# A change to a kernel

A Trainium2 kernel in raw Bass. Each change is traced through the code before it is run; then its result is given, and at the end why.

## The inputs

From the reference program:

~~~python
D_MODEL = 1024
BATCH = 1
SEQ = 1024
DEPTH = 2
DEC_BATCH = 8
DEC_SEQ = 4
PAST_LEN = 8192
PAGE_SIZE = 128
N_EVEN = (DEPTH + 1) // 2
N_ODD = DEPTH // 2
EPS = 1e-6
A_CH = 256
A_CONV = 31
B_HEAD_DIM = 64
B_HPG = 4
B_WINDOWS = (128, 512, 2048)
B_DILATIONS = (1, 4, 16)
B_GROUPS = 3
B_HEADS = B_GROUPS * B_HPG
B_SUB_WINDOW = 128
B_BLOCK = 128
N_BUCKETS = 32
MAX_DISTANCE = 2048
C_CH = 512
C_CONV = 3
D_CH = 512
D_GROUPS = 4
D_GROUP_CH = D_CH // D_GROUPS
D_CHUNK = 128
FFN_HIDDEN = -(-8 * D_MODEL // (3 * 256)) * 256
E_IN = 2 * A_CH + 3 * B_HEADS * B_HEAD_DIM
E_OUT_IN = A_CH + B_HPG * B_HEAD_DIM
O_IN = 3 * C_CH + 2 * D_CH
O_OUT_IN = C_CH + D_CH
kernel_name = "hybrid_confconv_dilattn_shortconv_gmlp_step"
~~~

The reference program's inputs, by name, type and shape:

~~~text
x_prompt: float32 [1, 1024, 1024]
x_sample: float32 [8, 4, 1024]
c_prompt: float32 [1, 1024]
c_sample: float32 [8, 1024]
state_a_conv: float32 [1, 8, 30, 256]
cache_b_kv0: float32 [1, 8, 128, 2, 4, 64]
cache_b_kv1: float32 [1, 8, 512, 2, 4, 64]
cache_b_kv2: float32 [1, 8, 2048, 2, 4, 64]
state_c_conv: float32 [1, 8, 2, 512]
rel_bias_table: float32 [32, 12]
ada_w: float32 [2, 1024, 6144]
ada_b: float32 [2, 6144]
norm_mix_g: float32 [2, 1024]
norm_ffn_g: float32 [2, 1024]
ffn_w_gate_up: float32 [2, 1024, 5632]
ffn_w_down: float32 [2, 2816, 1024]
final_norm_g: float32 [1024]
e_w_in: float32 [1, 1024, 2816]
a_conv_w: float32 [1, 31, 256]
a_conv_b: float32 [1, 256]
a_ln_g: float32 [1, 256]
a_ln_b: float32 [1, 256]
e_w_out: float32 [1, 512, 1024]
o_w_in: float32 [1, 1024, 2560]
c_conv_w: float32 [1, 3, 512]
c_conv_b: float32 [1, 512]
d_ln_g: float32 [1, 512]
d_ln_b: float32 [1, 512]
d_spatial_w: float32 [1, 4, 128, 128]
d_spatial_b: float32 [1, 4, 128]
o_w_out: float32 [1, 1024, 1024]
~~~

## The kernel

This version passes the check below. Parts that the changes do not touch are left out, as marked.

~~~python
from contextlib import ExitStack
from dataclasses import dataclass
import numpy as np
import concourse.bass as bass
from concourse import mybir
F32 = mybir.dt.float32
F32R = mybir.dt.float32r
ALU = mybir.AluOpType
ACT = mybir.ActivationFunctionType
AX_X = mybir.AxisListType.X
P = 128
D_MODEL = 1024
KT = D_MODEL // P
SEQ = 1024
NB, NS = 8, 4
S_TOK = NB * NS
TOK = SEQ + S_TOK
# ... lines 18 to 23 left out
C_CONV = 3
FFN = 2816
GROUPS = FFN // 256
N_BUCKETS, MAX_DISTANCE = 32, 2048
EPS = 1e-6
MASKED = -1e30
# ... lines 30 to 35 stand in the diff
    n = np.maximum(np.asarray(dist, dtype=np.int64), 0)
# ... lines 37 to 40 left out
def shape_constants():
    ident = np.eye(P, dtype=np.float32)
    rel = 255 - np.arange(REL)
    ok = (rel >= 0) & (rel <= P)
    prompt = np.zeros((N_BUCKETS + 1, 3, REL), np.float32)
# ... lines 46 to 48 left out
    onehot = np.zeros((N_BUCKETS, 6, 160), np.float32)
    mask = np.zeros((P, 3, 160), np.float32)
    steps = np.zeros((P, NS), np.float32)
# ... lines 52 to 57 left out
        onehot[t5_bucket(dist), s, np.arange(160)] = 1.0
    for g in (1, 2):
        dist = np.concatenate([(P - j) * DILATIONS[g], np.zeros(S_TOK, np.int64)])
        onehot[t5_bucket(dist), 3 + g, np.arange(160)] = 1.0
    mask[:, 0, :P] = np.where(j[None, :] >= row_s[:, None], 0.0, MASKED)
# ... lines 63 to 73 stand in the diff
    weights: str = ""
    col: int = 0
    role: str = ""
    layer: int = 0
    gate: int = 0
    src: str = ""
    slot: int = 0
# ... lines 81 to 86 stand in the diff
    nt: int = 0
    taps: tuple = ()
    k: int = 0
    k_tiles: list = None
    vec: int = 0
    c: int = 0
    ext: int = 0
    rel: int = 0
    rels: int = 0
    x: int = 0
    v: int = 0
    new: int = 0
    qk: object = None
    tr: dict = None
    pv: object = None
    kt: int = 0
    rows: int = 0
    tp: int = 0
    tn: int = 0
    tok: int = 0
    out: int = 0
# ... lines 108 to 144 stand in the diff
        for j, role in enumerate("qkv"):
            dense("project", "e_w_in", 2 + 3 * j + g, role=role, g=g)
# ... lines 147 to 168 stand in the diff
                      tp=take("misc"), tn=take("misc"), pv=take("big")))
    items.append(Item("combine", big=take("big", 2)))
    dense("down", "e_w_out", 1, layer=0, gate=2, src="mid", slot=1, ready=2)
# ... lines 172 to 178 stand in the diff
    norm(1, 0)
    items.append(Item("c_load"))
# ... lines 181 to 196 left out
    for j in range(2):
        dense("down", "o_w_out", 2 + j, layer=1, gate=2, src="h", slot=j, ready=5 + j)
# ... lines 199 to 216 stand in the diff
    base = (nc.sbuf_base + 31) // 32 * 32
    top = [base]
    TILE4 = TOK * 4
    def region(nbytes):
        top[0] += nbytes
        return top[0] - nbytes
# ... lines 223 to 229 stand in the diff
    def keep(name, shape, dt=F32):
        size = (int(np.prod(shape[1:])) * 4 + 31) // 32 * 32
        small[0] += size
        return at(name, small[0] - size, shape, dt)
# ... lines 234 to 238 left out
    w_raw = [at(f"w_raw{s}", R_W + 8192 * s, [P, 2048]) for s in range(NRAW)]
    w_hi = [at(f"w_hi{s}", R_W + 8192 * (2 + s), [P, 2048], F32R) for s in range(2)]
    w_lo = [at(f"w_lo{s}", R_W + 8192 * (4 + s), [P, 2048], F32R) for s in range(2)]
    tmp = at("tmp", R_T, [P, 4, TOK])
# ... lines 243 to 250 stand in the diff
    q_new = at("q_new", small[0] - 2048, [P, 3, 2, S_TOK])
    k_new = at("k_new", small[0] - 2048 + 768, [P, 3, 2, S_TOK])
# ... lines 253 to 259 left out
    x_tok = at("x_tok", R_MH, [P, 8, D_MODEL])
    xs_tok = at("xs_tok", R_T, [S_TOK, D_MODEL])
# ... lines 262 to 268 left out
    oh_s = at("oh_s", R_HH + 12800, [N_BUCKETS, 6, 160])
    mask_s = at("mask_s", R_HH + 16640, [P, 3, 160])
# ... lines 271 to 276 stand in the diff
    conv_a = at("conv_a", R_MH + 2 * TILE4, [P, 2, TOK])
# ... lines 278 to 296 left out
    den_s = at("den_s", R_T + 14848, [P, 4])
# ... lines 298 to 304 stand in the diff
    wsT = at("wsT", R_ML + 2 * TILE4 + 2048, [P, 4, P])
# ... lines 306 to 317 left out
    with ExitStack() as ctx:
        ps = ctx.enter_context(nc.psum_tensor("ps", [P, 8, 512], F32))
        def big(t):
            return ps[:, 3 * (t % 2):3 * (t % 2) + 3, :]
        def misc(q):
            return ps[:, 6 + q % 2, :]
        def sem(name):
            return ctx.enter_context(nc.semaphore(name))
        in_loaded, x_loaded, tabs_loaded = sem("in_loaded"), sem("x_loaded"), sem("tabs_loaded")
        raw_loaded = [sem(f"raw_loaded{s}") for s in range(NRAW)]
        w_hi_done, w_lo_done = sem("w_hi_done"), sem("w_lo_done")
        x_done = sem("x_done")
        big_ready, misc_ready = sem("big_ready"), sem("misc_ready")
        big_free = [sem(f"big_free{s}") for s in range(2)]
        misc_free = [sem(f"misc_free{s}") for s in range(2)]
        act_link, dve_link, pool_link = sem("act_link"), sem("dve_link"), sem("pool_link")
        c_silu, consts_made, tab_made, rel_made = sem("c_silu"), sem("consts_made"), sem("tab_made"), sem("rel_made")
        rel_stored, x_stored, x_back = sem("rel_stored"), sem("x_stored"), sem("x_back")
# ... lines 336 to 344 left out
        bias_loaded, bias_fixed, k_stored, kv_stored = (
            sem("bias_loaded"), sem("bias_fixed"), sem("k_stored"), sem("kv_stored"))
# ... lines 347 to 356 left out
        def big_evacuated(e, t):
            e.wait_ge(big_free[t % 2], t // 2 + 1)
        def misc_evacuated(e, q):
            e.wait_ge(misc_free[q % 2], q // 2 + 1)
        def in_blocks(dst, tile, do):
            do(dst[:, 0:2 * BLK].rearrange("p (b n) -> p b n", b=2), tile[:, 0:2, 0:BLK])
# ... lines 363 to 381 stand in the diff
        def steps(i, first, per_turn):
            return first if i is None else i * per_turn + first
# ... lines 384 to 396 left out
        def _(sp):
            def as_project(w):
                return w.rearrange("p (k n) -> p k n", k=KT)
            def as_down(w):
# ... lines 401 to 412 stand in the diff
                row = 0
                for name in names:
# ... lines 415 to 420 left out
                    sp.dma_start(vrow[row:row + k, set_, :], flat.rearrange("(r n) -> r n", n=P)).then_inc(in_loaded, 16)
# ... lines 422 to 450 stand in the diff
                                    .then_inc(raw_loaded[r % NRAW], 16)
                            else:
# ... lines 453 to 459 stand in the diff
                        kv, b = divmod(c, NB)
                        if 3 <= c < NB + 3:
                            sp.wait_ge(misc_ready, smp.kt + 5 * (c - 3) + 5)
                        elif c >= NB + 3:
                            sp.wait_ge(v_used, c - 3 - NB + 1)
# ... lines 465 to 490 left out
        def _(act):
            link = [0]
            def own(ins):
                link[0] += 1
# ... lines 495 to 525 stand in the diff
                        act.activation(tmp[:, 2, :] if k == 0 else nt[:, k, :], x[:, k, :], ACT.Square).then_inc(sq_made, 1)
# ... lines 527 to 538 left out
                    if it.kind == "final":
                        for m in range(1, 9, 2):
                            t = it.out + m
                            act.wait_ge(big_ready, t + 1)
# ... lines 543 to 549 stand in the diff
                        if it.role == "a_gate":
# ... lines 551 to 571 left out
                        elif it.role == "c_out":
# ... lines 573 to 579 stand in the diff
                        act.wait_ge(misc_ready, it.misc + m + 1)
                        act.activation(st_out[0:n, m:m + w // 256, :].rearrange("p a n -> p (a n)"),
                                       misc(it.misc + m)[0:n, 0:w], ACT.Copy).then_inc(misc_free[(it.misc + m) % 2], 1)
# ... lines 583 to 612 left out
                elif it.kind == "attend":
                    g = it.g
                    def store(j):
# ... lines 616 to 624 left out
                        else:
# ... lines 626 to 632 stand in the diff
                            act.wait_ge(misc_ready, it.tr[j] + 1)
                            act.activation(pt[:, j % 2, 0:w], misc(it.tr[j])[:, 0:w], ACT.Copy)\
                                .then_inc(misc_free[it.tr[j] % 2], 1)
# ... lines 636 to 645 left out
                elif it.kind == "ln":
                    nt_, C, first = it.nt, it.nt * P, 0 if it.which == "a" else 2
# ... lines 648 to 686 left out
                elif it.kind == "ffn":
                    first = 2 * GROUPS * it.layer
# ... lines 689 to 701 left out
                    with act.Fori(0, PAIRS) as i:
                        for k in range(2):
                            v0 = u + 2 + 3 * k
# ... lines 705 to 711 stand in the diff
                        act.wait_ge(cst_stored, 32)
# ... lines 713 to 733 left out
        def _(dve):
            link = [0]
            def own(ins):
                link[0] += 1
                ins.then_inc(dve_link, 1)
                dve.wait_ge(dve_link, link[0])
# ... lines 740 to 749 left out
            def low(dst, hi, src):
                return dve.tensor_tensor(dst, src, hi.bitcast(F32), ALU.subtract)
            for it in plan:
                if it.kind == "setup":
# ... lines 754 to 756 left out
                    dve.memset(acc_s, 0.0).then_inc(consts_made, 1)
# ... lines 758 to 774 stand in the diff
                        dve.tensor_copy(rel_rep[:, n, 0:REL], misc(q)[:, 0:REL]).then_inc(misc_free[q % 2], 1)
                    for n in range(2):
# ... lines 777 to 782 left out
                        if n == 1:
# ... lines 784 to 790 stand in the diff
                    dve.tensor_tensor(mod[:, 6 * layer + cb // 4, 2 * (cb % 4):2 * (cb % 4) + 2, :],
                                      misc(it.misc)[:, 0:18].rearrange("p (m c) -> p m c", m=2),
                                      vecs[:, col:col + 2].unsqueeze(2).to_broadcast([P, 2, 9]), ALU.add)\
                        .then_inc(misc_free[it.misc % 2], 1)
                elif it.kind in ("norm", "final"):
# ... lines 796 to 801 left out
# ... lines 802 to 810 stand in the diff
                    big_evacuated(dve, it.big)
# ... lines 812 to 819 stand in the diff
# ... lines 820 to 885 left out
                elif it.kind in ("conv", "c_conv"):
# ... lines 887 to 901 left out
                    for k in taps:
                        for m in range(2):
                            w = vecs[:, w0 + width * k + col + m:w0 + width * k + col + m + 1]
                            for sample in range(2):
# ... lines 906 to 911 left out
                                else:
                                    dve.wait_ge(done, before - 4 + 2 * m + sample + 1)
                                    ins = dve.scalar_tensor_tensor(dst, src, w, dst, ALU.mult, ALU.add)
                                ins.then_inc(done, 1)
                        before += 4
                elif it.kind == "tokens":
# ... lines 918 to 921 left out
                    for sb in range(8):
                        q = it.v + sb
                        dve.wait_ge(misc_ready, q + 1)
                        dve.tensor_copy(v_tok[:, sb, :], misc(q)[:, 0:256]).then_inc(misc_free[q % 2], 1)
                    dve.wait_ge(misc_ready, it.new + 1)
                    dve.tensor_copy(kv_rows.rearrange("p k c -> p (k c)"), misc(it.new)[0:S_TOK, :])\
# ... lines 928 to 939 stand in the diff
                            s = sc[:, i % 2, 0:2 * nk].rearrange("p (h k) -> p h k", h=2)
                            dve.wait_ge(misc_ready, q + 1)
                            ins = dve.tensor_tensor(s, misc(q)[:, 0:2 * nk].rearrange("p (h k) -> p h k", h=2),
                                                    bias[:, 2 * a:2 * a + 2, 256 - nk:256], ALU.add)
                            ins.then_inc(misc_free[q % 2], 1)
                            misc_evacuated(dve, q)
# ... lines 946 to 952 stand in the diff
                elif it.kind == "ln":
                    C, first = it.nt * P, 0 if it.which == "a" else 2
# ... lines 955 to 962 left out
                    for m in range(1, it.nt):
                        ins = dve.tensor_tensor(s, v[:, 0, :] if m == 1 else s, v[:, m, :], ALU.add)
# ... lines 965 to 968 left out
                    for m in range(it.nt):
                        ins = dve.scalar_tensor_tensor(blocks(v[:, m, :]), big(it.big)[:, :, 0:BLK], -float(D_MODEL // C),
# ... lines 971 to 1034 left out
                elif it.kind == "combine":
                    rows = nat.rearrange("p g n a c -> p g (n a) c")
                    C = comb
# ... lines 1038 to 1040 left out
                    for g in range(3):
                        ins = dve.tensor_tensor(C[:, 1 + g], C[:, 0], rows[:, g, :, 130:132], ALU.subtract)
# ... lines 1043 to 1140 left out
        def _(pool):
            link = [0]
            def own(ins):
                link[0] += 1
                ins.then_inc(pool_link, 1)
                pool.wait_ge(pool_link, link[0])
# ... lines 1147 to 1153 stand in the diff
                pool.wait_ge(w_lo_done, splits[0])
# ... lines 1155 to 1162 left out
            for it in plan:
                if it.kind == "setup":
                    pool.dma_start(tab, A["rel_bias_table"]).then_inc(tabs_loaded, 16)
                    pool.dma_start(oh_p, A["rel_prompt"]).then_inc(tabs_loaded, 16)
                    pool.dma_start(oh_s, A["rel_sample"]).then_inc(tabs_loaded, 16)
                    pool.dma_start(mask_s, A["mask_sample"]).then_inc(tabs_loaded, 16)
# ... lines 1169 to 1176 stand in the diff
# ... lines 1177 to 1181 left out
# ... lines 1182 to 1188 stand in the diff
                    pool.wait_ge(scales_made, n + 1)
                    for k in range(KT + 1):
# ... lines 1191 to 1196 left out
                        if k:
                            pool.wait_ge(nhi_made, 8 * n + k)
# ... lines 1199 to 1205 stand in the diff
                        moved[0] += 1
                elif it.kind == "tokens":
# ... lines 1208 to 1213 left out
                    pool.dma_start(bias, src).then_inc(bias_loaded, 16)
                    if g == 2:
                        pool.wait_ge(bias_loaded, 48)
                        splits_done()
                        pool.memset(bias[64:128, :, 128:192], MASKED).then_inc(bias_fixed, 1)
                elif it.kind == "x_back":
# ... lines 1220 to 1225 stand in the diff
                elif it.kind == "sample":
                    pool.wait_ge(big_ready, by_role["v", 2].big + 2)
# ... lines 1228 to 1238 left out
                elif it.kind == "ffn":
                    u = it.unit
                    split_lo(u + 1)
                    split_lo(u + 2)
# ... lines 1243 to 1249 stand in the diff
                elif it.kind == "d_load":
                    pool.wait_ge(big_ready, by_role["d_v", 0].big + 1)
                    pool.dma_start(ws_raw, A["d_spatial_w"][0].rearrange("g i j -> i g j")).then_inc(d_loaded, 16)
# ... lines 1253 to 1262 left out
        def _(pe):
            def big_slot(t, i=None):
                if t >= 2:
                    pe.wait_ge(big_free[t % 2], steps(i, t // 2, 12))
            def misc_slot(q):
                if q >= 2:
                    pe.wait_ge(misc_free[q % 2], q // 2)
# ... lines 1270 to 1280 left out
            def project(u, t, i=None, first=None):
                pe.wait_ge(w_lo_done, steps(i, u + 1, 6))
                halves = [w[u % 2].rearrange("p (k n) -> p k n", k=KT) for w in (w_hi, w_lo)]
# ... lines 1284 to 1286 left out
            def down(u, t, x_hi, x_lo, i=None):
                pe.wait_ge(w_lo_done, steps(i, u + 1, 6))
                halves = [w[u % 2].rearrange("p (k n) -> p k n", k=2) for w in (w_hi, w_lo)]
                for m in range(KT):
                    dense_tile(t + m, 2, lambda s, k: halves[s][:, k, m * P:m * P + P], x_hi, x_lo, i)
            def mean(t, src):
                big_slot(t)
                for b in range(3):
                    mm = pe.matmul(big(t)[:, b, 0:BLK], mean_w, src[:, b * BLK:b * BLK + BLK], start=True, stop=True)
# ... lines 1296 to 1302 stand in the diff
                        mm = pe.transpose(misc(it.vec)[:, col:col + n], vrow[0:n, set_, :], ident[0:n, 0:n])
# ... lines 1304 to 1311 left out
                    for m in range(2):
                        for half in range(2):
                            at_ = 240 * m + 120 * half
# ... lines 1315 to 1328 stand in the diff
                        misc_slot(q)
                        pe.matmul(misc(q)[:, 0:REL], tab_b[:, n, :], oh_p[:, n // HPG, :], start=True, stop=True)\
                            .then_inc(misc_ready, 1)
                    for n in range(2):
                        q = it.rels + n
                        misc_slot(q)
                        for s in range(3):
                            mm = pe.matmul(misc(q)[:, 160 * s:160 * s + 160],
                                           tab_s[:, max(0, 3 * n + s - 3)].rearrange("k h t -> k (h t)"),
# ... lines 1338 to 1351 stand in the diff
                    mean(it.big, tmp[:, 2, :])
                    if it.kind == "final":
                        pe.wait_ge(y_scaled, KT)
# ... lines 1355 to 1384 left out
                elif it.kind == "tokens":
# ... lines 1386 to 1399 left out
                    for n, sb in enumerate(it.k_tiles):
                        misc_slot(it.k + n)
                        for m in range(2):
                            mm = pe.transpose(misc(it.k + n)[:, m * P:m * P + P], qkv[:, 2 + m, sb * P:sb * P + P], ident)
# ... lines 1404 to 1410 stand in the diff
                            for h in range(2):
# ... lines 1412 to 1418 left out
                        if 0 <= i - 1 < 16:
                            j, n, q = i - 1, key_tiles(g, (i - 1) // 2), it.tr[i - 1]
                            pe.wait_ge(exp_done, 16 * g + j + 1)
                            misc_slot(q)
# ... lines 1423 to 1429 stand in the diff
                            misc_slot(q)
# ... lines 1431 to 1586 left out
    arrays, A, O = {}, {}, {}
# ... lines 1588 to 1590 left out
        A[name] = nc.dram_tensor(f"in_{name}", a.shape, mybir.dt.from_np(a.dtype), kind="ExternalInput").ap()
# ... lines 1592 to 1596 left out
~~~

## The check

Each version is built for the chip and then run in the instruction-level simulator with its race detector on. The run must end, and the outputs must be finite and agree with the reference within bounds. A version can fail by a data race, a semaphore race, a deadlock, NaN or inf, wrong values, a read of memory that it has not written, or a refusal by the build. The simulator fills memory that was never written with NaN and refuses most reads of bytes that still belong to an earlier tile.

## Change 1, to the kernel above

~~~diff
--- before.py
+++ after.py
@@ -30,6 +30,7 @@
 REL = 383
 EXT_A = A_CONV - 1
 EXT_C = C_CONV - 1
+ADA_UNITS = 2 * 6 * D_MODEL // 256
 V_ADA, V_MIX, V_FFN, V_FIN, V_AW, V_AB, V_ALG, V_ALB, V_CW, V_CB, V_DLG, V_DLB, V_ALL = (
     0, 96, 112, 128, 136, 198, 200, 202, 204, 216, 220, 224, 228)
 def t5_bucket(dist):
@@ -63,11 +64,11 @@
     mask[:, 0, P:] = np.where((col_b[None] == row_b[:, None]) & (col_s[None] <= row_s[:, None]), 0.0, MASKED)
     own = (col_b[None] == row_b[:, None]) & (col_s[None] == row_s[:, None])
     mask[:, 1:, P:] = np.where(own, 0.0, MASKED)[:, None]
-    return {"ident": ident, "rel_prompt": prompt, "rel_sample": onehot, "mask_sample": mask, "row_step": steps}
+    return {"ident": ident, "rel_prompt": prompt, "rel_sample": onehot, "mask_sample": mask, "row_step": steps,
+            "pair_sum": np.tile(np.eye(9, dtype=np.float32), (2, 1))}
 @dataclass(eq=False)
 class Item:
     kind: str
-    raw: int = None
     unit: int = None
     big: int = None
     misc: int = None
@@ -81,6 +82,7 @@
     ready: int = 0
     first: int = None
     g: int = None
+    i: int = 0
     j: int = None
     n: int = 0
     which: object = 0
@@ -108,37 +110,37 @@
 def key_tiles(g, sb):
     return 2 if (g == 0 and sb > 0) or (g == 1 and sb % 2 == 1) else 1
 def make_plan():
-    n = {"raw": 0, "unit": 0, "big": 0, "misc": 0, "norm": 0}
+    n = {"unit": 0, "big": 0, "misc": 0, "norm": 0}
     def take(what, count=1):
         n[what] += count
         return n[what] - count
     items = []
-    ada_next = [0]
-    waiting = []
-    def load_waiting():
-        while waiting:
-            waiting.pop(0).raw = take("raw")
-    def ada(count):
-        for _ in range(count):
-            if ada_next[0] < 48:
-                items.append(Item("ada", k=ada_next[0], raw=None, misc=take("misc")))
-                waiting.append(items[-1])
-                ada_next[0] += 1
+    ada_units, ada_open = [], []
+    def ada_out():
+        while ada_open:
+            items.append(Item("ada_out", k=ada_open.pop().k, misc=take("misc")))
+    def ada():
+        ada_out()
+        if len(ada_units) < ADA_UNITS:
+            ada_units.append(Item("ada", k=len(ada_units), unit=take("unit"), misc=take("misc")))
+            ada_open.append(ada_units[-1])
+            items.append(ada_units[-1])
     def dense(kind, weights, col, **kw):
-        items.append(Item(kind, weights=weights, col=col, raw=take("raw"), unit=take("unit"),
+        items.append(Item(kind, weights=weights, col=col, unit=take("unit"),
                           big=take("big", 2 if kind == "project" else 8), **kw))
-        load_waiting()
-    items.append(Item("setup", vec=take("misc"), c=take("misc"), ext=take("misc"), rel=take("misc", 12),
-                      rels=take("misc", 2), x=take("big", KT)))
-    ada(8)
-    load_waiting()
+    items.append(Item("setup", vec=take("misc"), c=take("misc"), ext=take("misc")))
+    for k in range(KT):
+        ada()
+        items.append(Item("x_in", k=k, x=take("big")))
+    ada_out()
+    items.append(Item("rel", rel=take("misc", 12), rels=take("misc", 2)))
     def norm(layer, which):
         items.append(Item("norm", layer=layer, which=which, n=take("norm"), big=take("big")))
     norm(0, 0)
     dense("project", "e_w_in", 1, role="a_gate", first=0)
-    ada(4)
+    ada()
     dense("project", "e_w_in", 0, role="a_lin")
-    ada(4)
+    ada()
     items.append(Item("a_state", misc=take("misc", 2)))
     tap = 0
     for g in range(3):
@@ -147,22 +149,26 @@
             if tap < A_CONV:
                 items.append(Item("conv", taps=(tap, min(A_CONV, tap + 4))))
                 tap += 4
-            ada(4)
+            ada()
         k_tiles = {0: [7], 1: [1, 3, 5, 7], 2: list(range(8))}[g]
         items.append(Item("tokens", g=g, v=take("misc", 8), new=take("misc"), k_tiles=k_tiles,
                           k=take("misc", len(k_tiles))))
         if g == 2:
             items.append(Item("ln", which="a", nt=2, big=take("big", 2)))
         qk, tr, pv = {}, {}, {}
-        for i in range(16 + 2):
+        for i in range(16 + 3):
+            if i % 2 == 0:
+                ada()
             if i < 16:
                 qk[i] = take("misc")
             if 0 <= i - 1 < 16:
                 tr[i - 1] = take("misc")
             if 0 <= i - 2 < 16:
                 pv[i - 2] = take("misc")
-        items.append(Item("attend", g=g, qk=qk, tr=tr, pv=pv))
-    ada(48)
+            items.append(Item("attend", g=g, i=i, qk=qk, tr=tr, pv=pv))
+    while len(ada_units) < ADA_UNITS:
+        ada()
+    ada_out()
     items.append(Item("x_back"))
     dense("down", "e_w_out", 0, layer=0, gate=2, src="mid", slot=0, ready=1)
     items.append(Item("sample", new=take("misc"), qk=take("big"), kt=take("misc", 8 * 5), rows=take("misc"),
@@ -172,7 +178,7 @@
     items.append(Item("gate_sample", layer=0, gate=2))
     def ffn(layer):
         norm(layer, 1)
-        items.append(Item("ffn", layer=layer, first=n["norm"] - 1, raw=take("raw", 3 * GROUPS),
+        items.append(Item("ffn", layer=layer, first=n["norm"] - 1,
                           unit=take("unit", 3 * GROUPS), big=take("big", 12 * GROUPS)))
         items.append(Item("gate_sample", layer=layer, gate=5))
     ffn(0)
@@ -199,18 +205,9 @@
     items.append(Item("gate_sample", layer=1, gate=2))
     ffn(1)
     items.append(Item("final", n=take("norm"), big=take("big"), out=take("big", 9)))
-    user = {}
-    for it in items:
-        if it.kind == "ada":
-            user[it.raw] = ("misc", it.misc)
-        elif it.kind in ("project", "down"):
-            user[it.raw] = ("unit", it.unit)
-        elif it.kind == "ffn":
-            for i in range(3 * GROUPS):
-                user[it.raw + i] = ("unit", it.unit + i)
-    return items, user, n
+    return items
 def build_trunk(nc: bass.Bass, A: dict, O: dict):
-    plan, raw_user, totals = make_plan()
+    plan = make_plan()
     NRAW = 2
     def align(n):
         return (n + 31) // 32 * 32
@@ -223,7 +220,7 @@
     R_X, R_HH, R_HL = region(KT * TILE4), region(KT * TILE4), region(KT * TILE4)
     R_MH, R_ML = region(4 * TILE4), region(4 * TILE4)
     R_W = region(6 * 8192)
-    R_T = region(17152)
+    R_T = region(KT * TILE4 // 2)
     def at(name, off, shape, dt=F32):
         return nc.alloc_sbuf_tensor_at(name, shape, dt, offset=off)[:]
     small = [top[0]]
@@ -243,8 +240,10 @@
     ident = keep("ident_sb", [P, P])
     mean_w = keep("mean_w", [P, P])
     eps = keep("eps", [P, 1])
+    pair_sum = keep("pair_sum_sb", [18, 9])
     vecs = keep("vecs", [P, V_ALL])
-    csT = keep("csT", [P, KT, 9])
+    cs = keep("cs", [P, KT, 2, 9], F32R)
+    small_cs = small[0] - 576
     mod = keep("mod", [P, 12, KT, 9])
     acc_s = keep("acc_s", [P, KT, S_TOK])
     new_qk = keep("new_qk", [P, 512])
@@ -271,6 +270,7 @@
     row_step = at("row_step", R_HH + 18560, [P, NS])
     bias_s0 = at("bias_s0", R_HH + 18592, [P, 3, 160])
     tab_s = at("tab_s", R_HH + 20512, [N_BUCKETS, 3, HPG, S_TOK])
+    ada_rows = [at("ada_rows0", R_HH + 25600, [18, 256]), at("ada_rows1", R_X + 32768, [18, 256])]
     rel_rep = at("rel_rep", R_HL, [P, 12, 384])
     qkv = at("qkv", R_X, [P, 6, SEQ])
     v_tok = at("v_tok", R_X + 24576, [P, 8, 256])
@@ -298,7 +298,7 @@
     nat = at("nat", R_HL, [P, 3, 8, 2, 132])
     comb = at("comb", R_HL + 25344, [P, 8, 16, 2])
     cext_p = at("cext_p", R_T + 2 * TILE4, [P, 2, EXT_C + SEQ])
-    cext_s = at("cext_s", R_T + 2 * TILE4 + align(2 * (EXT_C + SEQ) * 4), [P, 2, NB, EXT_C + NS])
+    cext_s = at("cext_s", small_cs, [P, 2, NB, EXT_C + NS])
     u_fm = at("u_fm", R_MH, [P, 4, TOK])
     ln_t = at("ln_t", R_ML, [P, 2, TOK])
     ws_raw = at("ws_raw", R_ML + 2 * TILE4, [P, 4, P])
@@ -363,19 +363,22 @@
             return do(dst[:, 2 * BLK:TOK], tile[:, 2, 0:BLK])
         def blocks(ap):
             return ap.rearrange("p (b n) -> p b n", b=3)
-        unit_raw, unit_big = {}, {}
+        unit_end = {}
         for it in plan:
-            if it.kind in ("project", "down"):
-                unit_raw[it.unit], unit_big[it.unit] = it.raw, it.big
+            if it.kind == "ada":
+                unit_end[it.unit] = (misc_ready, it.misc + 1)
+            elif it.kind in ("project", "down"):
+                unit_end[it.unit] = (big_ready, it.big + (2 if it.kind == "project" else 8))
             elif it.kind == "ffn":
-                for n in range(3 * GROUPS):
-                    unit_raw[it.unit + n] = it.raw + n
-                unit_big[it.unit], unit_big[it.unit + 1] = it.big, it.big + 2
+                unit_end[it.unit], unit_end[it.unit + 1] = (big_ready, it.big + 2), (big_ready, it.big + 4)
                 for g in range(1, GROUPS + 1):
-                    for n, t in enumerate((0, 2, 4) if g < GROUPS else (0,)):
-                        unit_big[it.unit + 3 * g - 1 + n] = it.big + 4 + 12 * (g - 1) + t
+                    for n, t in enumerate((2, 4, 12) if g < GROUPS else (8,)):
+                        unit_end[it.unit + 3 * g - 1 + n] = (big_ready, it.big + 4 + 12 * (g - 1) + t)
         attends = [it for it in plan if it.kind == "attend"]
         dense_items = [it for it in plan if it.kind in ("project", "down")]
+        ada_outs = [it for it in plan if it.kind == "ada_out"]
+        x_tiles = [it.x for it in plan if it.kind == "x_in"]
+        ada_misc = {it.k: it.misc for it in plan if it.kind == "ada"}
         by_role = {(it.role, it.j or it.g or 0): it for it in dense_items if it.kind == "project"}
         K_STORES = (2, 4, 8)
         PAIRS = (GROUPS - 1) // 2
@@ -401,12 +404,12 @@
                 return w.rearrange("p (k n) -> p k n", k=2)
             def load_raw(r, view, src):
                 if r >= NRAW:
-                    kind, number = raw_user[r - NRAW]
-                    sp.wait_ge(w_lo_done if kind == "unit" else misc_ready, number + 1)
+                    sp.wait_ge(w_lo_done, r - NRAW + 1)
                 sp.dma_start(view(w_raw[r % NRAW]), src).then_inc(raw_loaded[r % NRAW], 16)
             def columns(w, c):
                 return w.rearrange("(k p) n -> p k n", p=P)[:, :, 256 * c:256 * c + 256]
             sp.dma_start(ident, A["ident"]).then_inc(in_loaded, 16)
+            sp.dma_start(pair_sum, A["pair_sum"]).then_inc(in_loaded, 16)
             for set_, names in enumerate((
                     ("ada_b",), ("norm_mix_g", "norm_ffn_g", "final_norm_g"),
                     ("a_conv_w", "a_conv_b", "a_ln_g", "a_ln_b", "c_conv_w", "c_conv_b", "d_ln_g", "d_ln_b"))):
@@ -422,29 +425,30 @@
                     row += k
             sp.dma_start(c_rows[0:1, :], A["c_prompt"]).then_inc(in_loaded, 16)
             sp.dma_start(c_rows[1:9, :], A["c_sample"]).then_inc(in_loaded, 16)
-            for n in range(8):
-                sp.dma_start(x_tok[:, n, :], A["x_prompt"][0, n * P:(n + 1) * P, :]).then_inc(x_loaded, 16)
-            sp.dma_start(xs_tok, A["x_sample"].rearrange("b s d -> (b s) d")).then_inc(x_loaded, 16)
-            loads = sorted((it for it in plan if it.raw is not None), key=lambda it: it.raw)
+            loads = sorted((it for it in plan if it.unit is not None), key=lambda it: it.unit)
             smp = next(it for it in plan if it.kind == "sample")
             last_before_sample = next(it for it in dense_items if it.weights == "e_w_out" and it.col == 1)
             for it in loads:
+                if it.unit == 1:
+                    for n in range(8):
+                        sp.dma_start(x_tok[:, n, :], A["x_prompt"][0, n * P:(n + 1) * P, :]).then_inc(x_loaded, 16)
+                    sp.dma_start(xs_tok, A["x_sample"].rearrange("b s d -> (b s) d")).then_inc(x_loaded, 16)
                 if it.kind == "ada":
                     layer, cb = divmod(it.k, 24)
-                    load_raw(it.raw, as_project, columns(A["ada_w"][layer], cb))
+                    load_raw(it.unit, as_project, columns(A["ada_w"][layer], cb))
                 elif it.kind == "project":
-                    load_raw(it.raw, as_project, columns(A[it.weights][0], it.col))
+                    load_raw(it.unit, as_project, columns(A[it.weights][0], it.col))
                 elif it.kind == "down":
-                    load_raw(it.raw, as_down, A[it.weights][0][256 * it.col:256 * it.col + 256, :]
+                    load_raw(it.unit, as_down, A[it.weights][0][256 * it.col:256 * it.col + 256, :]
                              .rearrange("(k p) n -> p k n", p=P))
                 elif it.kind == "ffn":
                     up = A["ffn_w_gate_up"][it.layer].rearrange("(k p) n -> p k n", p=P)
                     down = A["ffn_w_down"][it.layer].rearrange("(k p) n -> p k n", p=P)
-                    load_raw(it.raw, as_project, up[:, :, 0:256])
-                    load_raw(it.raw + 1, as_project, up[:, :, FFN:FFN + 256])
+                    load_raw(it.unit, as_project, up[:, :, 0:256])
+                    load_raw(it.unit + 1, as_project, up[:, :, FFN:FFN + 256])
                     with sp.Fori(0, PAIRS) as i:
                         for n in range(6):
-                            r, k = it.raw + 2 + n, n // 3
+                            r, k = it.unit + 2 + n, n // 3
                             sp.wait_ge(w_lo_done, i * 6 + (it.unit + 3 + n - NRAW))
                             if n % 3 == 2:
                                 sp.dma_start(as_down(w_raw[r % NRAW]), down[:, bass.ds(i * 4 + 2 * k, 2), :])\
@@ -453,7 +457,7 @@
                                 col = i * 512 + (256 * (1 + k) + (FFN if n % 3 else 0))
                                 sp.dma_start(as_project(w_raw[r % NRAW]), up[:, :, bass.ds(col, 256)])\
                                     .then_inc(raw_loaded[r % NRAW], 16)
-                    load_raw(it.raw + 3 * GROUPS - 1, as_down, down[:, 2 * GROUPS - 2:2 * GROUPS, :])
+                    load_raw(it.unit + 3 * GROUPS - 1, as_down, down[:, 2 * GROUPS - 2:2 * GROUPS, :])
                 if it is last_before_sample:
                     sp.wait_ge(big_ready, by_role["v", 2].big + 2)
                     for c in range(2 * NB):
@@ -495,31 +499,35 @@
                 ins.then_inc(act_link, 1)
                 act.wait_ge(act_link, link[0])
             def split_hi(u, i=None, raw_turn=0):
-                r = unit_raw[u]
-                act.wait_ge(raw_loaded[r % NRAW], steps(i, 16 * (r // NRAW + 1), 16 * 6 // NRAW))
+                act.wait_ge(raw_loaded[u % NRAW], steps(i, 16 * (u // NRAW + 1), 16 * 6 // NRAW))
                 if u >= 2:
-                    act.wait_ge(big_ready, steps(i, unit_big[u - 1], 24))
-                act.activation(w_hi[u % 2], w_raw[r % NRAW], ACT.Copy).then_inc(w_hi_done, 1)
+                    act.wait_ge(unit_end[u - 2][0], steps(i, unit_end[u - 2][1], 24))
+                act.activation(w_hi[u % 2], w_raw[u % NRAW], ACT.Copy).then_inc(w_hi_done, 1)
             def evacuate(t, func, dst, i=None, **kw):
                 act.wait_ge(big_ready, steps(i, t + 1, 24))
                 return act.activation(blocks(dst), big(t)[:, :, 0:BLK], func, **kw).then_inc(big_free[t % 2], 1)
             for it in plan:
                 if it.kind == "setup":
-                    act.wait_ge(in_loaded, 16 * 15)
+                    act.wait_ge(in_loaded, 16 * 16)
                     act.activation(c_rows, c_rows, ACT.Silu).then_inc(c_silu, 1)
-                    for k in range(KT):
-                        if k % 2 == 0:
-                            continue
-                        act.wait_ge(big_ready, it.x + k + 1)
-                        act.activation(x[:, k, 0:SEQ].rearrange("p (b n) -> p b n", b=2), big(it.x + k)[:, 0:2, :], ACT.Copy)
-                        act.activation(x[:, k, SEQ:TOK], big(it.x + k)[:, 2, 0:S_TOK], ACT.Copy)\
-                            .then_inc(big_free[(it.x + k) % 2], 1)
+                    split_hi(0)
+                elif it.kind == "ada":
+                    split_hi(it.unit + 1)
+                    if it.k == 8:
+                        act.wait_ge(x_stored, 16)
+                    act.wait_ge(misc_ready, it.misc + 1)
+                    act.activation(ada_rows[it.k >= 8], misc(it.misc)[0:18, 0:256], ACT.Copy)\
+                        .then_inc(misc_free[it.misc % 2], 1)
+                elif it.kind == "x_in" and it.k % 2:
+                    act.wait_ge(big_ready, it.x + 1)
+                    act.activation(x[:, it.k, 0:SEQ].rearrange("p (b n) -> p b n", b=2), big(it.x)[:, 0:2, :], ACT.Copy)
+                    act.activation(x[:, it.k, SEQ:TOK], big(it.x)[:, 2, 0:S_TOK], ACT.Copy)\
+                        .then_inc(big_free[it.x % 2], 1)
                 elif it.kind in ("norm", "final"):
                     n = it.n
                     if n == 0:
-                        split_hi(0)
-                        for k in range(KT):
-                            big_evacuated(act, plan[0].x + k)
+                        for t in x_tiles:
+                            big_evacuated(act, t)
                     else:
                         act.wait_ge(x_done, n)
                     for k in range(KT):
@@ -543,7 +551,7 @@
                             act.activation(y_rows[:, m, :].rearrange("p (b n) -> p b n", b=2), big(t)[:, 0:2, :], ACT.Copy)\
                                 .then_inc(big_free[t % 2], 1)
                 elif it.kind == "project":
-                    if it.unit + 1 in unit_raw:
+                    if it.unit + 1 in unit_end:
                         split_hi(it.unit + 1)
                     for m in range(2):
                         t = it.big + m
@@ -573,7 +581,7 @@
                             big_evacuated(act, t)
                             act.activation(mid_hi[:, it.j, m, :], tmp[:, m, :], ACT.Copy).then_inc(mixed_hi, 1)
                 elif it.kind == "down":
-                    if it.unit + 1 in unit_raw:
+                    if it.unit + 1 in unit_end:
                         split_hi(it.unit + 1)
                 elif it.kind == "a_state":
                     for m, (n, w) in enumerate(((EXT_A, 256), (120, 512))):
@@ -626,7 +634,7 @@
                             for r in range(2):
                                 act.dma_start(rows.rearrange("(i r) c -> r i c", r=16)[2 * sb + r], src[64 * r:64 * r + 64, :])\
                                     .then_inc(o_stored[step % 4], 16)
-                    for i in range(16 + 3):
+                    for i in (it.i,):
                         if 0 <= i - 1 < 16:
                             j = i - 1
                             w = 256 * key_tiles(g, j // 2)
@@ -705,7 +713,7 @@
                             split_hi(v0 + 1, i)
                             hidden(1 + k, it.big + 4 + 12 * k, i, lambda: split_hi(v0 + 2, i))
                             split_hi(v0 + 3, i)
-                    if u + 3 * GROUPS in unit_raw:
+                    if u + 3 * GROUPS in unit_end:
                         split_hi(u + 3 * GROUPS)
                 elif it.kind == "c_conv":
                     if it.j:
@@ -758,17 +766,20 @@
                     dve.wait_ge(misc_ready, it.vec + 1)
                     dve.tensor_copy(vecs, misc(it.vec)[:, 0:V_ALL]).then_inc(misc_free[it.vec % 2], 1)
                     dve.wait_ge(misc_ready, it.c + 1)
-                    dve.tensor_copy(csT.rearrange("p k c -> p (k c)"), misc(it.c)[:, 0:9 * KT]).then_inc(misc_free[it.c % 2], 1)
+                    c_tile = misc(it.c)[:, 0:9 * KT].rearrange("p (k c) -> p k c", k=KT)
+                    own(dve.tensor_copy(cs[:, :, 0, :], c_tile))
+                    low(cs[:, :, 1, :], cs[:, :, 0, :], c_tile).then_inc(misc_free[it.c % 2], 1)
                     dve.wait_ge(tabs_loaded, 16 * 6)
                     dve.wait_ge(misc_ready, it.ext + 1)
                     own(dve.tensor_copy(st_fm, misc(it.ext)[:, 0:2 * NB * EXT_A]))
                     dve.tensor_copy(tab_s, tab.rearrange("k (g h) -> k g h", g=3).unsqueeze(3)
                                     .to_broadcast([N_BUCKETS, 3, HPG, S_TOK])).then_inc(misc_free[it.ext % 2], 1)
                     dve.tensor_copy(tab_b[0:N_BUCKETS], tab.unsqueeze(2).to_broadcast([N_BUCKETS, 12, P])).then_inc(tab_made, 1)
-                    for k in range(0, KT, 2):
-                        dve.wait_ge(big_ready, it.x + k + 1)
-                        dve.tensor_copy(x[:, k, 0:SEQ].rearrange("p (b n) -> p b n", b=2), big(it.x + k)[:, 0:2, :])
-                        dve.tensor_copy(x[:, k, SEQ:TOK], big(it.x + k)[:, 2, 0:S_TOK]).then_inc(big_free[(it.x + k) % 2], 1)
+                elif it.kind == "x_in" and it.k % 2 == 0:
+                    dve.wait_ge(big_ready, it.x + 1)
+                    dve.tensor_copy(x[:, it.k, 0:SEQ].rearrange("p (b n) -> p b n", b=2), big(it.x)[:, 0:2, :])
+                    dve.tensor_copy(x[:, it.k, SEQ:TOK], big(it.x)[:, 2, 0:S_TOK]).then_inc(big_free[it.x % 2], 1)
+                elif it.kind == "rel":
                     for n in range(12):
                         q = it.rel + n
                         dve.wait_ge(misc_ready, q + 1)
@@ -784,7 +795,7 @@
                             own(dve.tensor_tensor(bias_s0[:, 1:3, :], misc(q)[:, 160:480].rearrange("p (g n) -> p g n", g=2),
                                                   mask_s[:, 1:3, :], ALU.add))
                         dve.engine_nop().then_inc(misc_free[q % 2], 1)
-                elif it.kind == "ada":
+                elif it.kind == "ada_out":
                     layer, cb = divmod(it.k, 24)
                     dve.wait_ge(misc_ready, it.misc + 1)
                     col = V_ADA + 48 * layer + 2 * cb
@@ -802,9 +813,7 @@
                     if not final:
                         c = 6 * it.layer + 3 * it.which + 1
                         g0 = (V_FFN if it.which else V_MIX) + 8 * it.layer
-                        ada_last = [a for a in plan if a.kind == "ada" and a.k // 4 == c][-1]
-                        misc_evacuated(dve, ada_last.misc)
-                        misc_evacuated(dve, ada_last.misc - 1)
+                        misc_evacuated(dve, ada_outs[4 * c + 3].misc)
                         dve.scalar_tensor_tensor(mod[:, c, :, :], mod[:, c, :, :], 1.0,
                                                  vecs[:, g0:g0 + KT].unsqueeze(2).to_broadcast([P, KT, 9]), ALU.add, ALU.mult)\
                             .then_inc(scales_made, 1)
@@ -812,8 +821,8 @@
                     dve.reciprocal(total, root).then_inc(rs_made, 1)
                     dve.wait_ge(rs_made, n + 1)
                     if n == 0:
-                        for k in range(KT):
-                            big_evacuated(dve, plan[0].x + k)
+                        for t in x_tiles:
+                            big_evacuated(dve, t)
                         dve.wait_ge(rel_stored, 32)
                     def scaled(k):
                         dve.tensor_tensor(nt[:, k, :], x[:, k, :], total, ALU.mult).then_inc(xn_made, 1)
@@ -928,12 +937,13 @@
                         .then_inc(misc_free[it.new % 2], 1)
                 elif it.kind == "attend":
                     g = it.g
-                    dve.wait_ge(k_stored, 16 * K_STORES[g])
-                    if g == 2:
-                        dve.wait_ge(bias_fixed, 1)
-                    else:
-                        dve.wait_ge(bias_loaded, 16 * (g + 1))
-                    for i in range(16 + 2):
+                    if it.i == 0:
+                        dve.wait_ge(k_stored, 16 * K_STORES[g])
+                        if g == 2:
+                            dve.wait_ge(bias_fixed, 1)
+                        else:
+                            dve.wait_ge(bias_loaded, 16 * (g + 1))
+                    for i in (it.i,):
                         if i < 16:
                             step, a, n = 16 * g + i, i % 2, key_tiles(g, i // 2)
                             nk, q = P * n, it.qk[i]
@@ -946,7 +956,7 @@
                             if step >= 4:
                                 dve.wait_ge(o_stored[step % 4], o_stores(step - 4))
                             dve.tensor_reduce(o_rows[:, step % 4, 130:132], s, AX_X, ALU.max, negate=True).then_inc(sc_max, 1)
-                        if i >= 2:
+                        if 2 <= i < 18:
                             step, q = 16 * g + i - 2, it.pv[i - 2]
                             dve.wait_ge(misc_ready, q + 1)
                             dve.tensor_copy(o_rows[:, step % 4, 0:128], misc(q)[:, 0:128]).then_inc(misc_free[q % 2], 1)
@@ -1147,7 +1157,7 @@
             splits = [0]
             def split_lo(u, i=None):
                 pool.wait_ge(w_hi_done, steps(i, u + 1, 6))
-                pool.tensor_tensor(w_lo[u % 2], w_raw[unit_raw[u] % NRAW], w_hi[u % 2].bitcast(F32), ALU.subtract)\
+                pool.tensor_tensor(w_lo[u % 2], w_raw[u % NRAW], w_hi[u % 2].bitcast(F32), ALU.subtract)\
                     .then_inc(w_lo_done, 1)
                 splits[0] = u + 1
             def splits_done():
@@ -1169,8 +1179,12 @@
                     pool.dma_start(row_step, A["row_step"]).then_inc(tabs_loaded, 16)
                     pool.dma_start(st_rows, A["state_a_conv"][0].rearrange("(h b) t c -> (b t) h c", h=2))\
                         .then_inc(tabs_loaded, 16)
-                    for k in range(KT):
-                        big_evacuated(pool, it.x + k)
+                    split_lo(0)
+                elif it.kind == "ada":
+                    split_lo(it.unit + 1)
+                elif it.kind == "rel":
+                    for t in x_tiles:
+                        big_evacuated(pool, t)
                     pool.dma_start(d_x, x.rearrange("p k n -> p (k n)")).then_inc(x_stored, 16)
                     misc_evacuated(pool, it.rel + 11)
                     misc_evacuated(pool, it.rel + 10)
@@ -1182,7 +1196,6 @@
                 elif it.kind == "norm":
                     n, c = it.n, 6 * it.layer + 3 * it.which
                     if n == 0:
-                        split_lo(0)
                         pool.wait_ge(rel_stored, 32)
                     if n == 3:
                         pool.wait_ge(vd_stored, 16)
@@ -1199,7 +1212,7 @@
                             pool.tensor_tensor(h_lo[:, k - 1, :], nt[:, k - 1, :], h_hi[:, k - 1, :].bitcast(F32),
                                                ALU.subtract).then_inc(h_ready, 1)
                 elif it.kind in ("project", "down"):
-                    if it.unit + 1 in unit_raw:
+                    if it.unit + 1 in unit_end:
                         split_lo(it.unit + 1)
                     if it.kind == "project" and it.weights == "o_w_in" and moved[0] < NB:
                         move_caches(moved[0])
@@ -1216,10 +1229,12 @@
                         pool.wait_ge(bias_loaded, 48)
                         splits_done()
                         pool.memset(bias[64:128, :, 128:192], MASKED).then_inc(bias_fixed, 1)
+                        pool.wait_ge(bias_fixed, 1)
                 elif it.kind == "x_back":
                     last = attends[-1]
                     misc_evacuated(pool, last.pv[15])
                     misc_evacuated(pool, last.pv[14])
+                    misc_evacuated(pool, ada_outs[-1].misc)
                     pool.wait_ge(x_stored, 16)
                     pool.wait_ge(k_stored, 16 * K_STORES[2])
                     pool.dma_start(x.rearrange("p k n -> p (k n)"), d_x).then_inc(x_back, 16)
@@ -1243,7 +1258,7 @@
                     with pool.Fori(0, PAIRS) as i:
                         for n in range(6):
                             split_lo(u + 3 + n, i)
-                    if u + 3 * GROUPS in unit_raw:
+                    if u + 3 * GROUPS in unit_end:
                         split_lo(u + 3 * GROUPS)
                 elif it.kind == "c_load":
                     pool.dma_start(cst_rows, A["state_c_conv"][0].rearrange("b t c -> (b t) c")).then_inc(c_loaded, 16)
@@ -1296,7 +1311,7 @@
                 mm.then_inc(big_ready, 1)
             for it in plan:
                 if it.kind == "setup":
-                    pe.wait_ge(in_loaded, 16 * 15)
+                    pe.wait_ge(in_loaded, 16 * 16)
                     pe.wait_ge(consts_made, 1)
                     col = 0
                     for set_, n in enumerate((V_MIX, V_AW - V_MIX, V_ALL - V_AW)):
@@ -1315,14 +1330,15 @@
                             mm = pe.transpose(misc(it.ext)[:, at_:at_ + 120], st_rows[0:120, half, m * P:m * P + P],
                                               ident[0:120, 0:120])
                     mm.then_inc(misc_ready, 1)
+                elif it.kind == "x_in":
+                    k, t = it.k, it.x
                     pe.wait_ge(x_loaded, 16 * 9)
-                    for k in range(KT):
-                        t = it.x + k
-                        big_slot(t)
-                        for n in range(8):
-                            pe.transpose(big(t)[:, n // 4, (n % 4) * P:(n % 4) * P + P], x_tok[:, n, k * P:k * P + P], ident)
-                        pe.transpose(big(t)[:, 2, 0:S_TOK], xs_tok[:, k * P:k * P + P], ident[0:S_TOK, 0:S_TOK])\
-                            .then_inc(big_ready, 1)
+                    big_slot(t)
+                    for n in range(8):
+                        pe.transpose(big(t)[:, n // 4, (n % 4) * P:(n % 4) * P + P], x_tok[:, n, k * P:k * P + P], ident)
+                    pe.transpose(big(t)[:, 2, 0:S_TOK], xs_tok[:, k * P:k * P + P], ident[0:S_TOK, 0:S_TOK])\
+                        .then_inc(big_ready, 1)
+                elif it.kind == "rel":
                     pe.wait_ge(tab_made, 1)
                     for n in range(12):
                         q = it.rel + n
@@ -1338,14 +1354,22 @@
                                            oh_s[:, 3 * n + s, :], start=True, stop=True)
                         mm.then_inc(misc_ready, 1)
                 elif it.kind == "ada":
-                    r = it.raw
-                    pe.wait_ge(raw_loaded[r % NRAW], 16 * (r // NRAW + 1))
+                    pe.wait_ge(w_lo_done, it.unit + 1)
                     misc_slot(it.misc)
-                    w = w_raw[r % NRAW].rearrange("p (k n) -> p k n", k=KT)
+                    halves = [w[it.unit % 2].rearrange("p (k n) -> p k n", k=KT) for w in (w_hi, w_lo)]
+                    for k in range(KT):
+                        pe.matmul(misc(it.misc)[0:18, 0:256], cs[:, k].rearrange("p a c -> p (a c)"), halves[0][:, k, :],
+                                  start=(k == 0), stop=False, skip_group_check=True)
+                    for k in range(KT):
+                        mm = pe.matmul(misc(it.misc)[0:9, 0:256], cs[:, k, 0, :], halves[1][:, k, :],
+                                       start=False, stop=(k == KT - 1), skip_group_check=True)
+                    mm.then_inc(misc_ready, 1)
+                elif it.kind == "ada_out":
+                    misc_evacuated(pe, ada_misc[it.k])
+                    misc_slot(it.misc)
                     for m in range(2):
-                        for k in range(KT):
-                            mm = pe.matmul(misc(it.misc)[:, 9 * m:9 * m + 9], w[:, k, m * P:m * P + P], csT[:, k, :],
-                                           start=(k == 0), stop=(k == KT - 1))
+                        mm = pe.matmul(misc(it.misc)[:, 9 * m:9 * m + 9], ada_rows[it.k >= 8][:, m * P:m * P + P], pair_sum,
+                                       start=True, stop=True)
                     mm.then_inc(misc_ready, 1)
                 elif it.kind in ("norm", "final"):
                     pe.wait_ge(sq_summed, 7 * (it.n + 1))
@@ -1404,7 +1428,7 @@
                         mm.then_inc(misc_ready, 1)
                 elif it.kind == "attend":
                     g = it.g
-                    for i in range(16 + 2):
+                    for i in (it.i,):
                         if i < 16:
                             sb, a, n, q = i // 2, i % 2, key_tiles(g, i // 2), it.qk[i]
                             misc_slot(q)
@@ -1423,7 +1447,7 @@
                             for c in range(2 * n):
                                 mm = pe.transpose(misc(q)[:, c * P:c * P + P], sc[:, j % 2, c * P:c * P + P], ident)
                             mm.then_inc(misc_ready, 1)
-                        if i >= 2:
+                        if 2 <= i < 18:
                             j, n, q = i - 2, key_tiles(g, (i - 2) // 2), it.pv[i - 2]
                             sb, a = j // 2, j % 2
                             misc_evacuated(pe, it.tr[j])
~~~

### Trace

1. Hunks in order.
- Constants: `ADA_UNITS` = 2*6*1024/256 = 48; new input `pair_sum` [18, 9]; `Item` loses `raw`, gains `i`.
- `make_plan`: ada units enter the unit chain; new kinds `x_in`, `rel`, `ada_out`; `attend` becomes 19 items per group; `misc` renumbered.
- Memory: `R_T` 17152 to 16896; `pair_sum`; `csT` becomes `cs` F32R; `cext_s` moves onto `cs`; `ada_rows` at `R_HH + 25600` and `R_X + 32768`.
- `unit_end` replaces `unit_raw`/`unit_big`.
- SP: raw index becomes unit; x loads fall after unit 0's load; one more `in_loaded`.
- ACT: `split_hi` on units, ada evacuation, `x_in`, one-trip attend.
- DVE: hi/low of `cs`, `x_in`, `rel`, `ada_out`, new norm wait, attend guards.
- Pool: splits in setup and ada, `rel`, a `bias_fixed` wait, an extra `x_back` wait.
- PE: `x_in`, `rel`, new ada matmuls, `ada_out`, attend guards.

2. Plan numbers. Setup takes misc 0, 1, 2. Ada k takes 3+2k and its out 4+2k, so ada 7 is 17 and out 7 is 18; rel is 19..30 and rels 31, 32. Count: 8 in the opening, 2 around a_gate/a_lin, 9 in the q/k/v loop, then 10 per attend group (even i, 0..18). Before g=2 that is 39; ada 47 falls at i=16 and its out at i=18. All 48 outs exist, so the highest lookup, layer 1 `which` 1, c=10, `ada_outs[43]`, is valid.

3. Weight ring. The load of r waits `w_lo_done >= r-1`, the low split of r-2, and that split itself waited `w_hi_done >= r-1`. Both readers of `w_raw[r % 2]` are therefore done. `split_hi(u)` waits for `unit_end[u-2]`, the last matmul on that w_hi/w_lo slot. Trip u=2: `misc_ready >= 4`, ada 0's increment. u=9 (a_lin): `unit_end[7]` is `misc_ready >= 18`. Each ada, project and down item splits exactly the next unit, and unit 0 is split in setup on ACT and Pool.

4. FFN ends. Gate 0 ends at big+2 and up 0 at +4; for g=1 the ends are +6, +8, +16, from `(2, 4, 12)`. In the loop the first split is u+3, waiting `unit_end[u+1]` = big+4 plus 24 per turn. At turn 1 this is unit u+9, whose predecessor u+7 (g=2, n=2) ends at 4+12+12 = 28, which equals 4+24. The last down, g=11, ends at +8 past its base of 124, giving 132 = 12*11. These agree.

5. Opening deadlock? PE ada 0 waits `w_lo_done >= 1`: SP loads unit 0 unconditionally, ACT splits after Silu, Pool follows. ACT's `split_hi(1)` needs unit 1, which SP issues after nine unblocked x loads. `misc_evacuated(pe, 3)` wants `misc_free[1] >= 2`, namely q=1 and q=3; ACT supplies the latter without needing `ada_out`. No cycle.

6. `cs` readiness. PE reads it after `misc_slot(3)`, `misc_free[1] >= 1`. That increment sits on the `low(...)` instruction, and the hi copy before it is wrapped in `own`. Both halves are complete. DVE reads one PSUM input in each.

7. Ada arithmetic. `cs[:, k]` gives 18 stationary columns, hi then lo. Eight passes over w_hi fill rows 0..17, the first with `start=True`; eight over w_lo add hi to rows 0..8. The Trainium skill's PSUM page says a matmul without the first flag adds where the bit is set, and 0:18 by 256 columns was set in this quadrant. `pair_sum` stacks two identities, so out[m, c] = row c + row 9+c. Two nine-column matmuls then share a bank with `start=True` each; the second clears only bits, and nothing accumulates later. The F32R stationary of nine columns is new; the Trainium skill states no evenness rule for it, so a small builder risk remains.

8. `ada_rows` hazards. ACT writes for k+1 after `misc_ready` of ada k+1, which PE raises after out k on the same FIFO matmul stream. `ada_rows0` ends at 26624 inside `R_HH`; `tab_s` ends at 20512+1536 = 22048, while other `R_HH` neighbours are left out. It later becomes h_hi, but norm 0's scales wait for out 7's evacuation, and Pool waits `scales_made`.

9. `ada_rows1` overlays the last 1024 bytes of x: `v_tok` ends at 24576+8192 = 32768, so they meet without overlap. Could ada 8 overwrite x while it is read? The store is closed by `act.wait_ge(x_stored, 16)`. DVE's scaled read of x tile 7 feeds h_hi/h_lo, then a_gate's matmuls, which ACT waits for in a_gate's evacuation before ada 8. At the far end, `misc_evacuated(pool, ada_outs[-1].misc)` precedes the reload into `R_X`.

10. Interleaved attend: can an ada item wedge? At even i the misc order is qk[i-1], tr[i-2], pv[i-3], out, ada, qk[i], tr[i-1], pv[i-2]. Out needs tr[i-2] freed. ACT's item i evacuates `it.tr[j]` with `j = i - 1`, so tr[i-2] was freed in ACT's item i-1, before ACT stops at the ada. Had it been one item later, this would lock. Ada needs pv[i-3], freed by DVE item i-1. qk[i] needs out (DVE, earlier item); tr[i-1] needs ada (ACT, earlier); pv[i-2] needs qk[i], which DVE copies before pv in the same item.

11. Ends: i=0 has out, ada, qk0; i=1 has qk1 over ada and tr0 over qk0. At i=16: out, ada, tr15, pv14; i=17: pv15 over tr15; i=18: the last out over pv14, with no pv because of `2 <= i < 18`. The shared dictionaries are full before any engine walks the plan. The exp lines of ACT are left out, but PE's `exp_done` wait for i-1 is in unchanged relative position.

12. Norm wait. Only the fourth out of column c is awaited. Neighbouring outs are at least two misc numbers apart, with an ada between, so issuing the last required the earlier ones freed. Out 0 reads `vecs` after misc 4, whose slot required `misc_free[0] >= 2`, covering the copy of misc 0.

13. x tiles: x numbers are still big 0..7, DVE even and ACT odd; every old `plan[0].x + k` wait became `x_tiles`. `in_loaded` gains one increment and both shown waits become 16*16.

14. Space. `R_T` shrinks 256; `cs` adds 288, `pair_sum` 64: net +96 bytes. The total cannot be formed because several `keep` lines are left out. tmp needs 4*4224 = 16896, exactly `R_T`; `cext_p` ends at 8448+8208 = 16656. `cext_s` needs 384 of the 576 bytes of `cs`, whose last read is before layer 1.

15. `bias_fixed` is waited by Pool after its own memset, so it is satisfied; DVE's attend waits run once at i == 0 and cover later items.

16. Weighing: no fault was followed to a failure. The riskiest new access is the write of `ada_rows1` over x, closed by `act.wait_ge(x_stored, 16)` with a_gate's `big_ready`, and at reload by the added Pool wait. Residual doubt lies in unseen `R_HH` neighbours, the space margin and the nine-column F32R stationary. The forecast is that the version should pass.

Verdict before the run: it passes the check (chance of passing: 77 in 100).

### Result

The version passed the check.

## Why change 1 passed

A near version failed with a data race:

~~~text
RaceCondition: Serialization hazard (Pool instruction with Q7 core 0 writing SBUF partitions 64-79 then Pool instruction with Q7 core 4 writing SBUF partitions 64-79): the earlier instruction is Pool instruction #93 and engine Pool is only synchronized with Pool instructions through #91 when the current instruction issues; two Q7 cores both reading, or both writing, the same 16 SBUF partitions at the same time can corrupt data and hang the Pool engine (seen on trn2 hardware). Make the Pool engine wait for the earlier instruction's completion before it issues the current one.
Earlier instruction:
[cut]
~~~

From that version to this one:

~~~diff
--- before.py
+++ after.py
@@ -1230,4 +1230,5 @@
                         splits_done()
                         pool.memset(bias[64:128, :, 128:192], MASKED).then_inc(bias_fixed, 1)
+                        pool.wait_ge(bias_fixed, 1)
                 elif it.kind == "x_back":
                     last = attends[-1]
~~~

The easiest place to break is Pool's work after `pool.memset(bias[64:128, :, 128:192], MASKED)`. That memset starts at partition 64, so its core 0 writes partitions 64-79. The next Pool compute seen in the plan is `split_lo(it.unit + 1)` for the ada at i = 0 of group 2's attend. It spans all 128 partitions, so its core 4 writes 64-79. The split's own wait, on `w_hi_done`, says nothing about the memset.

The rule comes from the message and agrees with the Trainium skill's GPSIMD page: consecutive Pool instructions are no barrier between Q7 cores. `pool.wait_ge(bias_fixed, 1)` right after the memset supplies the completion wait, and `splits_done()` orders the splits before it.

The near version lacks only that wait. Its message names core 0 then core 4 on 64-79, and sync only through #91 where #93 is the earlier instruction. The earlier one is the memset: the added line waits only for its completion, and core 0 serves 64-79 only in an instruction that starts at partition 64. The listing is cut, so that the later one is the split is read from the plan.

In the kernel before the change, ada gave Pool no printed split. Pool's next split followed `x_back`, whose `misc_evacuated(pool, last.pv[15])` needs DVE work that comes after `dve.wait_ge(bias_fixed, 1)`. Adding splits between attend items removed that distance.

On a chip. No chip run of this version is shown, and a pass in the simulator leaves that open.

The trace in hindsight. The forecast was right, but without the deciding reason. Step 15 says the wait on `bias_fixed` "is satisfied" and never asks which Pool instruction follows the memset; step 16 ranks the x overlay first instead. Step 3 is false at "u=9 (a_lin)": a_gate is unit 8, ada 8 is unit 9 and a_lin is unit 10; its end value 18 is right. The other recounted numbers hold. Left-out lines carried the space total and the `R_HH` neighbours; ACT's exp order rested on unseen lines. The pass settles those and the nine-column F32R stationary for this build and the simulator only.

To carry over. When a change puts Pool work after a Pool instruction that starts at a partition other than 0, check that Pool waits for the earlier one's completion, since different Q7 cores may serve the same 16 partitions.
